# A change to a kernel

A Trainium2 kernel in raw Bass. Each change is traced through the code before it is run; then its result is given, and at the end why.

## The inputs

From the reference program:

~~~python
D_MODEL = 1024
BATCH = 1
SEQ = 128
DEPTH = 2
DEC_BATCH = 1
DEC_SEQ = 256
PAST_LEN = 128
GRID_W = 64
N_MIX = (DEPTH + 1) // 2
N_CONV = DEPTH // 2
MLA_HEADS = 8
MLA_NOPE = 64
MLA_ROPE = 32
MLA_V = 64
Q_LORA = 384
KV_LORA = 256
ROPE_BASE = 10000.0
Q_BLOCK = 128
RET_HEADS = 8
RET_DK = 64
RET_DV = 64
RET_CHUNK = 128
EVEN_SPLITS = (Q_LORA, KV_LORA, MLA_ROPE, RET_HEADS * RET_DK, RET_HEADS * RET_DK,
               RET_HEADS * RET_DV, RET_HEADS * RET_DV)
IN_EVEN = sum(EVEN_SPLITS)
MIX_WIDTH = MLA_HEADS * MLA_V + RET_HEADS * RET_DV
CONV_W = 3
D_FF = 2816
N_EXPERTS = 8
TOP_K = 2
D_FF_EXPERT = 2816
ALPHA = (2.0 * DEPTH) ** 0.25
BETA = (8.0 * DEPTH) ** -0.25
kernel_name = 'hybrid_mla_retention_shortconv_diffusion_step'
~~~

The reference program's inputs, by name, type and shape:

~~~text
x_prompt: float32 [1, 128, 1024]
x_sample: float32 [1, 256, 1024]
c: float32 [1, 1024]
cache_ckv: float32 [1, 1, 128, 256]
cache_kpe: float32 [1, 1, 128, 32]
state_ret_fwd: float32 [1, 1, 8, 64, 64]
state_ret_bwd: float32 [1, 1, 8, 64, 64]
c_ctx: float32 [1024]
w_mod: float32 [2, 1024, 6144]
b_mod: float32 [2, 6144]
ln_g: float32 [2, 2, 1024]
ln_b: float32 [2, 2, 1024]
w_in_mix: float32 [1, 1024, 2720]
q_a_gain: float32 [1, 384]
kv_a_gain: float32 [1, 256]
w_q_b: float32 [1, 384, 768]
w_kv_b: float32 [1, 256, 1024]
ret_decay_fwd: float32 [1, 8]
ret_decay_bwd: float32 [1, 8]
w_out_mix: float32 [1, 1024, 1024]
w_in_conv: float32 [1, 1024, 3072]
conv_w: float32 [1, 3, 1024]
w_out_conv: float32 [1, 1024, 1024]
ffn_gate: float32 [1, 1024, 2816]
ffn_up: float32 [1, 1024, 2816]
ffn_down: float32 [1, 2816, 1024]
router_w: float32 [1, 1024, 8]
router_b: float32 [1, 8]
exp_gate: float32 [1, 8, 1024, 2816]
exp_up: float32 [1, 8, 1024, 2816]
exp_down: float32 [1, 8, 2816, 1024]
~~~

## The kernel

This version passes the check below. Parts that the changes do not touch are left out, as marked.

~~~python
from contextlib import ExitStack
import numpy as np
import concourse.bass as bass
from concourse import mybir
from concourse.bass import ds
F32 = mybir.dt.float32
F32R = mybir.dt.float32r
I32 = mybir.dt.int32
ALU = mybir.AluOpType
ACT = mybir.ActivationFunctionType
AX = mybir.AxisListType.X
P = 128
D = 1024
KD = D // P
TILES = 3
T_ALL = TILES * P
# ... lines 17 to 22 left out
N_EXP = 8
# ... lines 24 to 34 left out
RAW = 3
SPLIT = 3
AHEAD = 2
PAIR = 256
PAIRS = FF // PAIR
# ... lines 40 to 45 left out
FFN_UNITS = 3 * PAIRS
GATHER_AT = FFN_UNITS - 5
# ... lines 48 to 63 left out
def _stream():
    out, at = [], {}
    def add(name, n, key=None):
        at[name if key is None else (name, key)] = len(out)
# ... lines 68 to 96 left out
STREAM, AT = _stream()
U_MOE = len(STREAM)
# ... lines 99 to 102 left out
def expert_unit(u):
    return U_MOE + u
R_COND, R_QG, R_CONVW, R_BMOD = 0, 16, 19, 43
def _constants():
    i = np.arange(P, dtype=np.float32)
    row, col = i[:, None], i[None, :]
    parts = {}
    parts["ident"] = np.eye(P, dtype=np.float32)
    parts["iota"] = np.broadcast_to(col, (P, P)).astype(np.float32)
    sel = np.zeros((P, 2, P), np.float32)
    sel[[0, 32], 0] = 1.0
    sel[[64, 96], 1] = 1.0
    parts["selrow"] = sel.reshape(P, -1)
# ... lines 116 to 121 stand in the diff
        c = np.ones((TILES, P, 2 * n), np.float32)
        s = np.zeros((TILES, P, 2 * n), np.float32)
        c[1:] = np.repeat(cos, 2, axis=1).reshape(2, P, 2 * n)
# ... lines 125 to 137 left out
    at, cols = 0, {}
# ... lines 139 to 145 left out
def weight_unit(w, n, expert=None):
    def halves(mat, c0, width, k0, nk):
        half = (nk + 1) // 2
        src = mat.rearrange("(k p) n -> p k n", p=P)
        return [(b - a, src[:, k0 + a:k0 + b, c0:c0 + width]) for a, b in ((0, half), (half, nk))]
    def rows(mat, k0):
        src = mat.rearrange("(k p) n -> p k n", p=P)
        return [(1, src[:, k0 + a:k0 + a + 1, :]) for a in (0, 1)]
    def ffn(gate, up, down, i):
        for phase in (0, 1):
            pairs, downs = PHASE_PAIRS[phase], PHASE_DOWN[phase]
            if i < 2 * len(pairs):
                chunk = CHUNK_PAIRS[PHASE_CHUNKS[phase][i // 4]]
                c, k0 = chunk[0] * PAIR, 4 * (i % 2)
                if len(chunk) == 2:
                    return halves((gate, up)[i % 4 // 2], c, WIDE, k0, 4)
                return [(4, m.rearrange("(k p) n -> p k n", p=P)[:, k0:k0 + 4, c:c + PAIR]) for m in (gate, up)]
            i -= 2 * len(pairs)
            if i < len(downs):
                return rows(down, 2 * pairs[0] + 2 * i)
            i -= len(downs)
# ... lines 167 to 170 left out
        layer, v, half = MOD_CHUNKS[key]
# ... lines 172 to 186 left out
def unit_parts(n):
    name, key, _ = STREAM[n] if n < U_MOE else ("moe", None, 0)
# ... lines 189 to 192 left out
def build(nc, t, outs):
    ctx = ExitStack()
    with ctx:
        sems = {}
        def sem(name):
            if name not in sems:
                sems[name] = ctx.enter_context(nc.semaphore(name))
            return sems[name]
        KB = 1024
# ... lines 202 to 205 left out
        at = [base + 64]
# ... lines 207 to 211 left out
        def place(name, shape, dtype, where, offset=0):
            return nc.alloc_sbuf_tensor_at(name, shape, dtype, offset=where + offset)
        def own(name, shape, dtype=F32):
            words = int(np.prod(shape[1:]))
            return place(name, shape, dtype, region((words * 4 + 31) // 32 * 32))
# ... lines 217 to 220 left out
        X = place("X", [P, TILES, D], F32, R_X)
        R_H, R_G, R_P, R_Y = region(24 * KB), region(24 * KB), region(36 * KB), region(12 * KB)
        R_S = region(9 * KB)
# ... lines 224 to 235 left out
        small = own("small", [P, 64])
# ... lines 237 to 239 left out
        def cst(name):
            a, b = CONST_AT[name]
            return const[:, a:b]
        ident = cst("ident")
# ... lines 244 to 246 left out
        qnT = [place(f"qnT_{x}", [P, KQ, T_ALL], F32R, R_P, ret_cols + o * tile_bytes) for x, o in (("hi", 1), ("lo", 2))]
# ... lines 248 to 277 left out
        gT = [place(f"gT_{x}", [P, KD, T_ALL], F32R, R_G, o * KB) for x, o in (("hi", 0), ("lo", 12))]
# ... lines 279 to 282 left out
        m4_mid = [place(f"m4_mid_{x}", [P, 512], F32R, R_P, o * tile_bytes) for x, o in (("hi", 2), ("lo", 1))]
# ... lines 284 to 288 left out
        conv_y = place("conv_y", [P, 2, T_ALL], F32, R_P, 31 * KB)
        hfT = place("hfT", [P, KD, T_ALL], F32, R_P, 0)
        rt = place("rt", [P, 12, TILES, N_EXP], F32, R_P, 24 * KB)
        mix = [place(f"mix_{x}", [P, TILES, HD], F32, R_Y, o * KB) for x, o in (("att", 0), ("ret", 6))]
        Y = place("Y", [P, TILES, D], F32, R_Y)
# ... lines 294 to 303 stand in the diff
        kv_gain = place("kv_gain", [P, KV_LORA], F32, R_S, 1 * KB)
        junk = place("junk", [P, Q_LORA], F32, R_G, 3 * KB)
        prod_dense = place("prod_dense", [P, 3, WIDE], F32, R_G, 18 * KB)
        prod_exp = place("prod_exp", [P, 2, WIDE], F32, R_S)
# ... lines 308 to 318 stand in the diff
        stats = own("stats", [P, TILES, 2, 6])
        mv = own("mv", [P, TILES, 4])
        den = own("den", [P, TILES, HEADS])
        mx = own("mx", [P, 2, 2])
        ps = ctx.enter_context(nc.psum_tensor("ps", [P, 8, 512], F32))
        block = ctx.enter_context(nc.Block())
        def val(k, per, e):
            return k if e is None else e * per + k
        def act_split(act, n, e=None):
            s = n % SPLIT
            if n >= SPLIT:
                act.wait_ge(sem("w_used"), val(n - SPLIT + 1, FFN_UNITS, e))
            for part, cols in enumerate(unit_parts(n)):
                act.wait_ge(sem(f"raw_landed{n % RAW}_{part}"), val(16 * (n // RAW + 1), 16 * FFN_UNITS // RAW, e))
                nc.scalar.copy(w_hi[:, s, cols], raw[:, n % RAW, cols]).then_inc(sem("w_hi_ready"), 1)
        def dve_split(dve, n, e=None):
            s = n % SPLIT
            for part, cols in enumerate(unit_parts(n)):
                dve.wait_ge(sem("w_hi_ready"), val(2 * n + part + 1, 2 * FFN_UNITS, e))
                nc.vector.tensor_tensor(w_lo[:, s, cols], raw[:, n % RAW, cols], w_hi[:, s, cols].bitcast(F32),
                                        ALU.subtract).then_inc(sem("w_ready"), 1)
        def splitter(one):
            done = [0]
            def upto(n, ahead=AHEAD):
                while done[0] < min(n + ahead + 1, U_MOE + AHEAD + 1):
                    one(done[0])
                    done[0] += 1
            return upto
        class Routed:
            def __init__(self, eng, kind, name):
# ... lines 349 to 382 stand in the diff
                nc.switch_bb(f"{name}_next{e}")
        def split_in_loop(eng, one, u, e):
            if u + AHEAD < FFN_UNITS:
# ... lines 386 to 389 left out
        class Weights:
            def __init__(self, pe, n, e=None):
                pe.wait_ge(sem("w_ready"), val(2 * n + 2, 2 * FFN_UNITS, e))
                self.hi, self.lo = w_hi[:, n % SPLIT, :], w_lo[:, n % SPLIT, :]
            def used(self, ins):
                ins.then_inc(sem("w_used"), 1)
# ... lines 396 to 411 left out
        def _(sp):
            def load(n, e=None):
                for (nk, src), (part, cols) in zip(weight_unit(t, n, e), enumerate(unit_parts(n))):
                    if n >= RAW:
                        parts = part + 1 if cols.stop <= unit_parts(n - RAW)[part].stop else 2
                        sp.wait_ge(sem("w_ready"), val(2 * (n - RAW) + parts, 2 * FFN_UNITS, e))
                    dst = raw[:, n % RAW, cols].rearrange("p (k n) -> p k n", k=nk)
                    sp.dma_start(dst, src).then_inc(sem(f"raw_landed{n % RAW}_{part}"), 16)
            def rows(at, n, part, src, name="rows_in"):
# ... lines 421 to 447 left out
        def _(pool):
            step = [0]
            def chain(ins):
                step[0] += 1
                ins.then_inc(sem("pool_step"), 1)
                pool.wait_ge(sem("pool_step"), step[0])
            def get(dst, src, name):
                pool.dma_start(dst, src).then_inc(sem(name), 16)
            pool.wait_ge(sem("w_used"), 3)
            get(X[:, 0, :], t["x_prompt"][0], "x_in")
            get(X[:, 1:3, :], t["x_sample"][0].rearrange("(t p) d -> p t d", p=P), "x_in")
            pool.wait_ge(sem("w_used"), 2 * len(MOD_FIRST))
# ... lines 460 to 469 left out
            pool.tensor_tensor(small[:, 8:14], small[:, 0:6], cst("mhalf")[:, 0:6], ALU.pow).then_inc(sem("rms_pow"), 1)
# ... lines 471 to 494 left out
            for i in range(TILES):
                pool.wait_ge(sem("hn_var"), i + 1)
                pool.tensor_tensor(small[:, 24:32], small[:, 16:24], cst("mhalf"), ALU.pow).then_inc(sem("hn_pow"), 1)
            for k in range(4):
                layer, sub = k // 2, k % 2
# ... lines 500 to 512 stand in the diff
                    get(gate_bias[:, :], t["b_mod"][nl][nv * D:(nv + 1) * D].unsqueeze(0).broadcast_to([P, D]), "gbias_in")
                for i in range(TILES):
                    if k == 3 and i == 2:
                        pool.wait_ge(sem("x_ready"), TILES * k + 1)
                        pool.wait_ge(sem("ln_rows_in"), 32 * (k + 1))
                        chain(pool.tensor_tensor(X[:, 0, :], X[:, 0, :], last_rows[:, 0, :], ALU.mult))
                        pool.tensor_tensor(X[:, 0, :], X[:, 0, :], last_rows[:, 1, :], ALU.add).then_inc(sem("y_ready0"), 1)
                    pool.wait_ge(sem("ln_var"), TILES * k + i + 1)
                    pool.tensor_tensor(mv[:, i, 3:4], mv[:, i, 2:3], cst("mhalf")[:, 0:1], ALU.pow).then_inc(sem("ln_pow"), 1)
                if k == 2:
                    get(gate_bias_last[:, :], t["b_mod"][1][5 * D:6 * D].unsqueeze(0).broadcast_to([P, D]), "gbias_in")
                    get(rank_tab[:, :, :], t["ranks"].rearrange("p (a n) -> p a n", a=2), "ranks_in")
            pool.wait_ge(sem("small_out"), 16 * 4)
        @block.tensor
        def _(pe):
            mm = nc.tensor.matmul
            pending = []
            def mod_products(g, halves=(0, 1)):
# ... lines 531 to 535 left out
                for half in halves:
                    w = Weights(pe, AT["mod", g] + half)
                    for k in range(4):
                        kc, cols = 4 * half + k, slice(k * 512, (k + 1) * 512)
# ... lines 540 to 542 left out
            def mod_post(g, conds=(0, 1)):
# ... lines 544 to 548 left out
                if g in GATES:
                    pe.wait_ge(sem("selrow_ready"), 1)
                    pe.wait_ge(sem("m4_lo"), GATES.index(g) + 1)
                    hi, lo = gate_parts(g)
# ... lines 553 to 575 left out
            def turn_x(k, tiles=range(TILES)):
                for i in tiles:
                    if k:
                        pe.wait_ge(sem("x_ready"), TILES * (k - 1) + i + 1)
                    for half in (0, 1):
                        for j in range(4):
                            kc = 4 * half + j
# ... lines 583 to 590 left out
            pe.wait_ge(sem("rows_in"), 16 * 6)
# ... lines 592 to 926 left out
            def ffn(src, unit, tiles, e, before_unit=lambda u: None, before_tile=lambda u, i: None,
# ... lines 928 to 948 left out
                for phase in (0, 1):
# ... lines 950 to 992 left out
                    for d_ in down(prodT, PHASE_DOWN[phase], lambda j, u=u: unit(u + j), acc, tiles, phase == 0 or not single,
                                   phase == 1 or not single, ready, e, by_tile=e is None and phase == 1,
                                   between=between):
# ... lines 996 to 1014 left out
            ffn(hT, dense_unit, TILES, None, dense_mods, dense_input, after_phase=dense_phase,
                between=lambda: turn_x(2, (0,)))
# ... lines 1017 to 1041 left out
            def ready_conv(k):
                if k == 0:
                    pe.wait_ge(sem("by_lo"), KD)
            for g in MOD_LAST:
                mod_products(g)
            for _ in down(byT, [2] * 4, lambda j: U_OUT1 + j, all_banks, TILES, True, True, ready_conv, by_tile=True,
                          between=lambda: turn_x(3, (0,))):
# ... lines 1049 to 1070 left out
                   rt[:, 0, 0:TILES - lag, :], start=lag == 0, stop=lag == TILES - 1)
            for j in range(TILES):
                last = mm(ps[:, 6, 3 * N_EXP:4 * N_EXP], rank_tab[:, 1, :], rt[:, 0, j, :], start=j == 0, stop=j == TILES - 1)
            last.then_inc(sem("ranks_out"), 1)
# ... lines 1075 to 1080 stand in the diff
                    cols = slice(half * 512, half * 512 + 512)
                    for x in (0, 1):
                        for i in range(TILES):
# ... lines 1084 to 1112 stand in the diff
            mod_post(MOD_LAST[1], (1,))
# ... lines 1114 to 1174 stand in the diff
            step = [0]
            def chain(ins):
                step[0] += 1
                ins.then_inc(sem("act_step"), 1)
                act.wait_ge(sem("act_step"), step[0])
            def mod_copy(g):
                act.wait_ge(sem("w_used"), AT["mod", g] + 2)
                dst = gate_parts(g)[0] if g in GATES else mod_sums(g)
                nc.scalar.copy(dst, ps[:, 6, :]).then_inc(sem("m4_ready"), 1)
# ... lines 1184 to 1188 left out
            def modulate(norm, shift, scale, dst=None):
                for n in range(2 * TILES):
# ... lines 1191 to 1207 left out
                    if dst is None:
                        act.wait_ge(sem("hf_ready"), done + 1)
                        nc.scalar.copy(hT[0][:, 4 * half:4 * half + 4, cols], out).then_inc(sem("hT_hi"), 1)
# ... lines 1211 to 1226 left out
                act.wait_ge(sem("w_used"), n + 1)
# ... lines 1228 to 1260 left out
                    act.wait_ge(sem("w_used"), done + 1)
# ... lines 1262 to 1284 left out
                    act.wait_ge(sem("w_used"), AT["proj", (RET_CHUNKS[chunk], half)] + 1)
# ... lines 1286 to 1353 left out
            def ffn(unit, tiles, e, splits, after_phase):
                pairs0, chunks0 = (0, 0) if e is None else (PAIRS, CHUNKS)
                per, per_chunk = (None, None) if e is None else (PAIRS, CHUNKS)
                prod = hidden(e)
                def hidden_hi(c):
                    act.wait_ge(sem("pT_turned"), val(pairs0 + c + 1, per, e))
                    k = 2 * (c - PHASE_PAIRS[0 if c < 6 else 1][0])
                    for i in range(tiles):
                        b = (7 if i == 2 else 6) if tiles == 3 else 6 + c % 2
                        o = (i % 2) * PAIR
                        last = nc.scalar.copy(prodT[0][:, k:k + 2, i * P:(i + 1) * P],
                                              ps[:, b, o:o + PAIR].rearrange("p (j n) -> p j n", j=2))
                    last.then_inc(sem("pT_hi"), 1)
                u = 0
                for phase in (0, 1):
                    waiting = []
                    for c in PHASE_CHUNKS[phase]:
                        wide = len(CHUNK_PAIRS[c]) == 2
                        for q in range(4 if wide else 2):
                            splits(u)
                            u += 1
                            if waiting:
                                hidden_hi(waiting.pop(0))
                            if q == 1:
                                act.wait_ge(sem("w_used"), val(unit(u - 1) + 1, FFN_UNITS, e))
                                n = WIDE if wide else PAIR
                                for i in range(tiles):
                                    last = nc.scalar.activation(prod[i][:, 0:n], ps[:, i, 0:n], ACT.Silu)
                                last.then_inc(sem("sg_ready"), 1)
                        waiting = list(CHUNK_PAIRS[c])
                    for d_ in range(len(PHASE_DOWN[phase])):
                        splits(u)
                        u += 1
                        if waiting:
                            hidden_hi(waiting.pop(0))
                    after_phase(phase, u)
            def dense_phase(phase, u):
                if phase == 0:
                    act.wait_ge(sem("w_used"), dense_unit(u - 1) + 1)
# ... lines 1393 to 1406 left out
            for f in range(4):
                for third in range(3):
                    unit = AT["conv", (f, third)]
                    split(unit)
                    for j in (0, 1):
# ... lines 1412 to 1414 left out
                        else:
                            act.wait_ge(sem("w_used"), unit + 1)
                        if third == 0:
                            if f:
                                act.wait_ge(sem("z_ready"), 2 * (f - 1) + j + 1)
                            nc.scalar.copy(conv_c[:, j, :], ps[:, m % 6, 0:T_ALL]).then_inc(sem("conv_c_in"), 1)
                        if third == 2:
                            act.wait_ge(sem("by_ready"), 2 * f + j + 1)
                            nc.scalar.copy(byT[0][:, 2 * f + j, :], conv_y[:, j, :]).then_inc(sem("by_hi"), 1)
# ... lines 1424 to 1428 left out
            split(U_MOE)
            act.wait_ge(sem("folded"), 3)
            modulate(3, 6, 7, dst=hfT)
            for n in range(2 * TILES):
# ... lines 1433 to 1491 stand in the diff
            step = [0]
            tt, ts = nc.vector.tensor_tensor, nc.vector.tensor_scalar
            stt = nc.vector.scalar_tensor_tensor
            def chain(ins):
                step[0] += 1
                ins.then_inc(sem("dve_step"), 1)
                dve.wait_ge(sem("dve_step"), step[0])
            def mod_out(g, conds=(0, 1)):
                layer, v, half = MOD_CHUNKS[g]
                posts = MOD_POSTS[MOD_ORDER.index(g)]
                if v % 3 == 2:
                    if g in GATES:
                        hi, lo = gate_parts(g)
                        dve.wait_ge(sem("m4_ready"), MOD_ORDER.index(g) + 1)
                        tt(lo, ps[:, 6, :], hi.bitcast(F32), ALU.subtract).then_inc(sem("m4_lo"), 1)
# ... lines 1507 to 1514 left out
                else:
# ... lines 1516 to 1519 left out
                    slot = 4 * layer + 2 * (v // 3) + v % 3
                    stt(mod_col[:, slot, 4 * half:4 * half + 4, :], src, float(v % 3), b, ALU.add, ALU.add).then_inc(sem("post_done"), 1)
# ... lines 1522 to 1539 left out
            def full_rows(k, i):
                rows = ln_rows if k < 2 else ln_rows_late
# ... lines 1542 to 1552 left out
            def layer_norm(k, summed, ready):
# ... lines 1554 to 1601 left out
                        dve.wait_ge(sem("w_used"), last_unit + 1)
# ... lines 1603 to 1812 left out
            def ffn(unit, tiles, e, splits, after_phase):
                pairs0, chunks0 = (0, 0) if e is None else (PAIRS, CHUNKS)
                per, per_chunk = (None, None) if e is None else (PAIRS, CHUNKS)
                prod = hidden(e)
                def hidden_lo(c):
                    dve.wait_ge(sem("pT_hi"), val(pairs0 + c + 1, per, e))
                    k = 2 * (c - PHASE_PAIRS[0 if c < 6 else 1][0])
                    for i in range(tiles):
                        b = (7 if i == 2 else 6) if tiles == 3 else 6 + c % 2
                        o = (i % 2) * PAIR
                        last = tt(prodT[1][:, k:k + 2, i * P:(i + 1) * P],
                                  ps[:, b, o:o + PAIR].rearrange("p (j n) -> p j n", j=2),
                                  prodT[0][:, k:k + 2, i * P:(i + 1) * P].bitcast(F32), ALU.subtract)
                    last.then_inc(sem("pT_lo"), 1)
                u = 0
                for phase in (0, 1):
                    waiting = []
                    for c in PHASE_CHUNKS[phase]:
                        wide = len(CHUNK_PAIRS[c]) == 2
                        for _ in range(4 if wide else 2):
                            splits(u)
                            u += 1
                            if waiting:
                                hidden_lo(waiting.pop(0))
                        waiting = list(CHUNK_PAIRS[c])
                        dve.wait_ge(sem("sg_ready"), val(chunks0 + c + 1, per_chunk, e))
                        dve.wait_ge(sem("w_used"), val(unit(u - 1) + 1, FFN_UNITS, e))
                        for i in range(tiles):
                            up = ps[:, tiles + i, :] if wide else ps[:, i, PAIR:2 * PAIR]
                            n = WIDE if wide else PAIR
                            last = tt(prod[i][:, 0:n], prod[i][:, 0:n], up, ALU.mult)
                        last.then_inc(sem("prod_ready"), 1)
                    for d_ in range(len(PHASE_DOWN[phase])):
                        splits(u)
                        u += 1
                        if waiting:
                            hidden_lo(waiting.pop(0))
                    after_phase(phase, u)
            def dense_phase(phase, u):
                if phase == 0:
                    dve.wait_ge(sem("w_used"), dense_unit(u - 1) + 1)
# ... lines 1854 to 1880 left out
            for f in range(4):
                for third in range(3):
                    unit = AT["conv", (f, third)]
                    split(unit)
                    for j in (0, 1):
# ... lines 1886 to 1892 left out
                                dve.wait_ge(sem("w_used"), unit + 1)
# ... lines 1894 to 1904 left out
                        elif third == 2:
                            if j == 0:
                                dve.wait_ge(sem("conv_out"), 3 * f + third + 1)
                            else:
                                dve.wait_ge(sem("w_used"), unit + 1)
                            tt(conv_y[:, j, :], bank[:, 0:T_ALL], conv_y[:, j, :], ALU.mult).then_inc(sem("by_ready"), 1)
                            dve.wait_ge(sem("by_hi"), k + 1)
                            tt(byT[1][:, k, :], conv_y[:, j, :], byT[0][:, k, :].bitcast(F32), ALU.subtract).then_inc(sem("by_lo"), 1)
# ... lines 1913 to 1925 left out
            for u in range(4):
                split(U_OUT1 + u, AHEAD if u < 3 else 1)
            layer_norm(2, acc, sums_ready(2, U_OUT1 + 3))
# ... lines 1929 to 1936 stand in the diff
            b8 = lambda ap: ap.unsqueeze(1).broadcast_to([P, TILES, N_EXP])
            dve.wait_ge(sem("rtr_in"), 32)
            chain(tt(R(1), ps[:, 6, 0:24].rearrange("p (i n) -> p i n", i=TILES), b8(rt_bias[:, :]), ALU.add))
            m1, m2, ix = small[:, 32:35], small[:, 36:39], small[:, 40:43]
# ... lines 1941 to 1949 left out
            tt(R(0), R(3), R(5), ALU.add).then_inc(sem("chosen"), 1)
            dve.wait_ge(sem("chosen"), 1)
            tt(small[:, 0:TILES], m2, m1, ALU.subtract).then_inc(sem("chosen_max"), 1)
            for n in range(2 * TILES):
                i, q = n // 2, n % 2
                dve.wait_ge(sem("Ht_hi"), n + 1)
                tt(H_tok[1][:, i, q * 512:(q + 1) * 512], ps[:, n, :],
                   H_tok[0][:, i, q * 512:(q + 1) * 512].bitcast(F32), ALU.subtract).then_inc(sem("Ht_lo"), 1)
            dve.wait_ge(sem("ranks_out"), 1)
            chain(nc.vector.memset(posm[:, :, N_EXP:], -1.0))
            pm = posm[:, :, 0:N_EXP]
# ... lines 1961 to 1963 left out
            def select(g, s, column):
                for i in range(TILES):
                    last = ts(sel[:, i, :], cst("iota"), float(s * P), posm[:, i, column], ALU.add, ALU.is_equal)
                last.then_inc(sem("sel_ready"), 1)
            def gathered_lo(g, bank, s):
                for half in (0, 1):
                    cols = slice(s * P, (s + 1) * P)
# ... lines 1971 to 2048 stand in the diff
    import concourse.bacc as bacc
    from concourse.bass_utils import run_bass_kernel_spmd
    nc = bacc.Bacc("TRN2", target_bir_lowering=False, num_devices=1)
    arrays = {k: np.ascontiguousarray(v) for k, v in inputs.items()}
# ... lines 2053 to 2066 left out
~~~

## The check

Each version is built for the chip and then run in the instruction-level simulator with its race detector on. The run must end, and the outputs must be finite and agree with the reference within bounds. A version can fail by a data race, a semaphore race, a deadlock, NaN or inf, wrong values, a read of memory that it has not written, or a refusal by the build. The simulator fills memory that was never written with NaN and refuses most reads of bytes that still belong to an earlier tile.

## Change 1, to the kernel above

~~~diff
--- before.py
+++ after.py
@@ -116,6 +116,8 @@
     parts["selcol"] = np.ascontiguousarray(sel[:, :, 0])
     parts["decay_at"] = np.stack([i + 1, P - 1 - i, i, P - i], 1)
     parts["rank8"] = np.broadcast_to(100.0 - np.arange(8, dtype=np.float32), (P, 8)).astype(np.float32)
+    parts["row8"] = np.broadcast_to(T_ALL * np.arange(8, dtype=np.float32), (P, 8)).astype(np.float32)
+    parts["token"] = np.stack([i + P * n for n in range(TILES)], 1)
     parts["mhalf"] = np.full((P, 8), -0.5, np.float32)
     def tables(cos, sin):
         n = cos.shape[1]
@@ -294,10 +296,12 @@
         mixT = [place(f"mixT_{x}", [P, KD, T_ALL], F32R, R_H, o * KB) for x, o in (("hi", 0), ("lo", 12))]
         kNT = [place("kNT_hi", [P, 4, 4 * P], F32R, R_S), place("kNT_lo", [P, 4, 4 * P], F32R, R_X)]
         mask_c = place("mask_c", [P, 4, P], F32, R_S, 4 * KB)
-        y_st = [place(f"y_{x}", [P, 4, PAIR], F32R, R_P, o * KB) for x, o in (("hi", 0), ("lo", 4))]
-        y_last = [gT[0][:, 4 * x:4 * x + 4, P:T_ALL] for x in (0, 1)]
-        g_rows = place("g_rows", [P, KD, T_ALL], F32, R_G, 12 * KB)[:, 0:4, P:T_ALL]
-        g_rows_more = place("g_rows_more", [P, 4, PAIR], F32, R_P, 8 * KB)
+        g_rows = place("g_rows", [P, D], F32, R_S, 4608)
+        g_rows_more = place("g_rows_more", [P, D], F32, R_P, 14 * KB)
+        h_full = place("h_full", [P, TILES, D], F32, R_P, 0)
+        y_two = place("y_two", [P, TILES, D], F32, R_H, 8 * KB)
+        h_dram = nc.dram_tensor("h_rows", [T_ALL, D], F32).ap()
+        y_dram = nc.dram_tensor("y_rows", [N_EXP * T_ALL, D], F32).ap()
         E = place("E", [P, 2, 3 * P], F32, R_Y, 6 * KB)
         ET = place("ET", [P, 2, 3 * P], F32, R_Y, 9 * KB)
         ckv_c = place("ckv_c", [P, KV_LORA], F32, R_S, 0)
@@ -308,11 +312,12 @@
         prod_exp_more = place("prod_exp_more", [P, 1, WIDE], F32, R_COND_T, 1536)
         sel = place("sel", [P, TILES, P], F32R, R_COND_T)
         ret_s = place("ret_s", [P, 2, 4, P], F32, R_S)
-        selT = place("selT", [P, 3, T_ALL], F32R, R_S, 4608)
         rank_tab = place("rank_tab", [P, 2, P], F32, R_P, 26 * KB)
         ln_rows_late = place("ln_rows_late", [P, 2, D], F32, R_P, 27 * KB)
         posm = own("posm", [P, TILES, N_EXP + 1])
-        comb = own("comb", [P, TILES, N_EXP + 1])
+        wt = own("wt", [P, 2, TILES])
+        y_at = own("y_at", [P, 2, TILES], I32)
+        row_at = own("row_at", [P, 1], I32)
         counts = own("counts", [P, N_EXP], I32)
         rtr_w = own("rtr_w", [P, KD, N_EXP])
         rt_bias = own("rt_bias", [P, N_EXP])
@@ -349,34 +354,34 @@
                 self.eng, self.kind, self.name = eng, kind, name
                 self.entry = eng.mark_branch_hint_location()
                 self.counts = [eng.alloc_register(f"{name}_count{e}") for e in range(N_EXP)]
-                self.behind = [eng.alloc_register(f"{name}_{what}") for what in ("tiles", "scatters")]
+                self.behind = [eng.alloc_register(f"{name}_{what}") for what in ("tiles", "parts")]
                 for e in range(N_EXP):
                     eng.reg_load(self.counts[e], counts[0:1, e:e + 1])
                 for reg in self.behind:
                     eng.reg_mov(reg, 0)
             def so_far(self):
                 return (self.eng.snap(self.behind[0], min_val=0, max_val=3 * N_EXP),
-                        self.eng.snap(self.behind[1], min_val=0, max_val=6 * N_EXP))
+                        self.eng.snap(self.behind[1], min_val=0, max_val=3 * N_EXP))
             def add(self, tiles):
                 self.eng.reg_add(self.behind[0], self.behind[0], tiles)
-                self.eng.reg_add(self.behind[1], self.behind[1], (1, 4, 6)[tiles - 1])
+                self.eng.reg_add(self.behind[1], self.behind[1], (0, 2, 3)[tiles - 1])
             def by_tiles(self, e, expert):
                 eng, name = self.eng, self.name
-                count, (tiles0, scat0) = self.counts[e], self.so_far()
+                count, (tiles0, parts0) = self.counts[e], self.so_far()
                 way = eng.br_lt(count, P + 1, on_true=f"{name}_one{e}", on_false=f"{name}_more{e}")
                 if e == 0:
                     way.branch_hint(self.entry)
                 with nc.body(f"{name}_one{e}", valid_engines=[self.kind]):
                     past = eng.mark_branch_hint_location()
-                    expert(1, e, tiles0, scat0)
+                    expert(1, e, tiles0, parts0)
                     self.add(1)
                     eng.br(f"{name}_next{e}").branch_hint(past)
                 with nc.body(f"{name}_more{e}", valid_engines=[self.kind]):
                     with eng.If(eng.snap(count, min_val=0, max_val=T_ALL) < 2 * P + 1):
-                        expert(2, e, tiles0, scat0)
+                        expert(2, e, tiles0, parts0)
                         self.add(2)
                     with eng.Else():
-                        expert(3, e, tiles0, scat0)
+                        expert(3, e, tiles0, parts0)
                         self.add(3)
                     eng.nop()
                     eng.br(f"{name}_next{e}")
@@ -500,13 +505,25 @@
                 if k == 0:
                     pool.wait_ge(sem("mix_ready"), TILES)
                 elif k == 3:
-                    pool.wait_ge(sem("gathers_done"), 1)
+                    pool.wait_ge(sem("h_landed"), 16)
+                    for e in range(1, N_EXP):
+                        pool.wait_ge(sem("row_ready"), e)
+                        pool.indirect_dma_start(g_rows[:, :], None, h_dram, bass.IndirectOffsetOnAxis(row_at[:, 0:1], 0)
+                                                ).then_inc(sem("rows_landed"), 16)
+                    pool.wait_ge(sem("w_used"), U_MOE + (N_EXP - 1) * FFN_UNITS + 1)
                 else:
                     pool.wait_ge(sem("x_full"), TILES * k)
                     if k == 2:
                         pool.wait_ge(sem("by_lo"), KD)
                 for j, name in enumerate(("ln_g", "ln_b")):
                     get((ln_rows, ln_rows, ln_rows_late, last_rows)[k][:, j, :], t[name][layer, sub].unsqueeze(0).broadcast_to([P, D]), "ln_rows_in")
+                if k == 3:
+                    pool.wait_ge(sem("y_at_ready"), 1)
+                    pool.wait_ge(sem("y_all"), 1)
+                    for i in range(TILES):
+                        for r, y in enumerate((Y, y_two)):
+                            pool.indirect_dma_start(y[:, i, :], None, y_dram, bass.IndirectOffsetOnAxis(y_at[:, r, i:i + 1], 0)
+                                                    ).then_inc(sem(f"y_in{i}"), 16)
                 if k < 2:
                     nl, nv = ((0, 5), (1, 2))[k]
                     pool.wait_ge(sem("post_done"), MOD_POSTS[GATE_PLACE[k] + 2])
@@ -1075,6 +1092,7 @@
             mod_post(MOD_LAST[0], (1,))
             pe.wait_ge(sem("Ht_hi"), 2 * TILES)
             pe.wait_ge(sem("Ht_lo"), 2 * TILES)
+            pe.wait_ge(sem("h_in"), 2 * TILES)
             def gather(g, bank):
                 pe.wait_ge(sem("sel_ready"), g + 1)
                 for half in (0, 1):
@@ -1084,29 +1102,20 @@
                             last = mm(ps[:, bank + half, :], sel[:, i, :], H_tok[x][:, i, cols],
                                       start=x + i == 0, stop=x == 1 and i == TILES - 1)
                     last.then_inc(sem("g_out"), 1)
+            def next_rows(g, bank):
+                pe.wait_ge(sem("sel_ready"), g + 1)
+                for i in range(TILES):
+                    last = mm(ps[:, bank, 0:1], sel[:, i, :].bitcast(F32), cst("token")[:, i:i + 1],
+                              start=i == 0, stop=i == TILES - 1)
+                last.then_inc(sem("g_out"), 2)
             def turn_rows(g, bank, rows):
                 for half in (0, 1):
                     pe.wait_ge(sem("g_in"), g * 2 + 2)
                     for k in range(4):
                         kc = 4 * half + k
                         last = nc.tensor.transpose(ps[:, bank + half, k * P:(k + 1) * P],
-                                                   rows[:, kc // 2, kc % 2 * P:(kc % 2 + 1) * P], ident)
+                                                   rows[:, kc * P:(kc + 1) * P], ident)
                     last.then_inc(sem("g_turned"), 1)
-            def turn_selection(bank):
-                for i in range(TILES):
-                    last = nc.tensor.transpose(ps[:, bank, i * P:(i + 1) * P], sel[:, i, :].bitcast(F32), ident)
-                last.then_inc(sem("selT_out"), 1)
-            def scatter(q, bank, slot, y, steps):
-                if 0 in steps:
-                    pe.wait_ge(sem("yst_lo"), q + 1)
-                for m in steps:
-                    i, half = m // 2, m % 2
-                    pe.wait_ge(sem("y_added"), q * 6 + (m + 5))
-                    out = ps[:, bank + m % 2, :].rearrange("p (a n) -> p a n", a=2)
-                    for x in (0, 1):
-                        last = mm(out, selT[:, slot, i * P:(i + 1) * P], y[x][:, 2 * half:2 * half + 2, :],
-                                  start=x == 0, stop=x == 1)
-                    last.then_inc(sem("y_out"), 1)
             gather(0, 4)
             mod_post(MOD_LAST[1], (0,))
             turn_rows(0, 4, g_rows)
@@ -1114,61 +1123,41 @@
             pe.wait_ge(sem("counts_ready"), 1)
             route = Routed(pe, mybir.EngineType.PE, "pe")
             pe.wait_ge(sem("post_done"), MOD_POSTS[-1])
-            def expert(tiles, e, tiles0, scat0):
+            def expert(tiles, e, tiles0, parts0):
                 bank = 6 if tiles == 3 else 4
-                pe.wait_ge(sem("y_added"), scat0 * 6 + 6)
                 pe.wait_ge(sem("g_hi"), tiles0 * 2 + 2)
                 pe.wait_ge(sem("g_lo"), tiles0 * 2 + 2)
-                if e == 0:
-                    pe.nop().then_inc(sem("y_out"), 6)
                 if tiles > 1:
                     if e:
-                        scatter(scat0, bank, 0, y_last, range(6))
-                        pe.wait_ge(sem("y_added"), scat0 * 6 + 12)
-                    turn_selection(bank)
+                        pe.wait_ge(sem("y_staged"), tiles0)
                     for s in range(1, tiles):
                         g = tiles0 + s
-                        pe.wait_ge(sem("selT_ready"), g)
                         gather(g, bank)
                         turn_rows(g, bank, g_rows_more)
                         pe.wait_ge(sem("g_hi"), g * 2 + 2)
                         pe.wait_ge(sem("g_lo"), g * 2 + 2)
-                        turn_selection(bank)
                 def between(u):
-                    if tiles == 1 and u < 3:
-                        if e:
-                            scatter(scat0, bank, 0, y_last, range(2 * u, 2 * u + 2))
-                    elif tiles == 1 and u == 4:
-                        pe.wait_ge(sem("y_added"), scat0 * 6 + 12)
-                        turn_selection(bank)
+                    if e and tiles == 1 and u == 2:
+                        pe.wait_ge(sem("y_staged"), tiles0)
                     elif e == N_EXP - 1:
                         pass
-                    elif u == GATHER_AT:
-                        pe.wait_ge(sem("selT_ready"), tiles0 + tiles)
+                    elif u == (GATHER_AT if tiles == 3 else GATHER_AT - 2):
                         if tiles == 3:
                             pe.wait_ge(sem("pT_lo"), val(PAIRS + PAIRS, PAIRS, e))
-                        else:
-                            pe.wait_ge(sem("y_added"), scat0 * 6 + (6 * (tiles if tiles > 1 else 0) + 12))
-                        gather(tiles0 + tiles, bank)
+                        next_rows(tiles0 + tiles, bank)
                     elif u == GATHER_AT + 2:
+                        pe.wait_ge(sem("rows_landed"), 16 * (e + 1))
                         turn_rows(tiles0 + tiles, bank, g_rows)
-                def scatters(phase):
+                def sums_out(phase):
                     if tiles == 1:
                         return
                     if phase == 0:
-                        pe.wait_ge(sem("selT_ready"), tiles0 + tiles)
-                    elif e < N_EXP - 1:
-                        pe.wait_ge(sem("g_hi"), (tiles0 + tiles) * 2 + 2)
-                        pe.wait_ge(sem("g_lo"), (tiles0 + tiles) * 2 + 2)
-                    for s in range(tiles - phase):
-                        scatter(scat0 + (1 + phase * tiles + s), bank, tiles - 1 - s, y_st, range(6))
-                ffn(gT, expert_unit, tiles, e, after_unit=between, after_phase=scatters)
+                        pe.wait_ge(sem("y_part"), parts0 + tiles)
+                    else:
+                        pe.wait_ge(sem("y_staged"), tiles0 + (tiles - 1))
+                ffn(gT, expert_unit, tiles, e, after_unit=between, after_phase=sums_out)
             for e in range(N_EXP):
                 route.by_tiles(e, expert)
-            total = route.so_far()[1]
-            pe.wait_ge(sem("y_added"), total * 6 + 6)
-            pe.nop().then_inc(sem("gathers_done"), 1)
-            scatter(total, 4, 0, y_last, range(6))
         @block.scalar
         def _(act):
             split = splitter(lambda n: act_split(act, n))
@@ -1433,59 +1422,61 @@
                 i, q = n // 2, n % 2
                 act.wait_ge(sem("Ht_turned"), n + 1)
                 nc.scalar.copy(H_tok[0][:, i, q * 512:(q + 1) * 512], ps[:, n, :]).then_inc(sem("Ht_hi"), 1)
+            for n in (4, 5, 0, 1, 2, 3):
+                i, q = n // 2, n % 2
+                nc.scalar.copy(h_full[:, i, q * 512:(q + 1) * 512], ps[:, n, :]).then_inc(sem("h_in"), 1)
+            act.wait_ge(sem("h_in"), 2 * TILES)
+            act.dma_start(h_dram.rearrange("(i p) n -> p i n", p=P), h_full[:, :, :]).then_inc(sem("h_landed"), 16)
             act.wait_ge(sem("chosen_max"), 1)
             nc.scalar.activation(small[:, 8:8 + TILES], small[:, 0:TILES], ACT.Exp).then_inc(sem("gate_exp"), 1)
             def rows_in(g, bank, rows):
                 for half in (0, 1):
                     act.wait_ge(sem("g_out"), g * 2 + (half + 1))
-                    nc.scalar.copy(rows[:, 2 * half:2 * half + 2, :],
-                                   ps[:, bank + half, :].rearrange("p (a n) -> p a n", a=2)).then_inc(sem("g_in"), 1)
+                    nc.scalar.copy(rows[:, 512 * half:512 * half + 512], ps[:, bank + half, :]).then_inc(sem("g_in"), 1)
             def gathered_hi(g, bank, s):
                 for half in (0, 1):
                     act.wait_ge(sem("g_turned"), g * 2 + (half + 1))
                     nc.scalar.copy(gT[0][:, 4 * half:4 * half + 4, s * P:(s + 1) * P],
                                    ps[:, bank + half, :].rearrange("p (k n) -> p k n", k=4)).then_inc(sem("g_hi"), 1)
-            def selection_in(g, bank, slot):
-                act.wait_ge(sem("selT_out"), g + 1)
-                nc.scalar.copy(selT[:, slot, :], ps[:, bank, 0:T_ALL]).then_inc(sem("selT_ready"), 1)
             rows_in(0, 4, g_rows)
             gathered_hi(0, 4, 0)
+            act.wait_ge(sem("h_landed"), 16)
             act.wait_ge(sem("counts_ready"), 1)
             route = Routed(act, mybir.EngineType.Activation, "act")
-            def expert(tiles, e, tiles0, scat0):
+            def expert(tiles, e, tiles0, parts0):
                 bank = 6 if tiles == 3 else 4
                 if tiles > 1:
-                    selection_in(tiles0, bank, tiles - 1)
                     for s in range(1, tiles):
                         g = tiles0 + s
                         rows_in(g, bank, g_rows_more)
                         gathered_hi(g, bank, s)
-                        selection_in(g, bank, tiles - 1 - s)
                 def splits(u):
                     split_in_loop(act, act_split, u, e)
-                    if tiles == 1 and u == 5:
-                        selection_in(tiles0, bank, 0)
-                    elif e == N_EXP - 1:
-                        pass
-                    elif u == GATHER_AT + 1:
-                        rows_in(tiles0 + tiles, bank, g_rows)
-                    elif u == GATHER_AT + 3:
+                    if u == GATHER_AT + 3 and e < N_EXP - 1:
                         gathered_hi(tiles0 + tiles, bank, 0)
                 def stage(phase, u):
                     if tiles == 1 and phase == 0:
                         return
-                    act.wait_ge(sem("w_used"), val(expert_unit(u), FFN_UNITS, e))
+                    if e and (tiles == 1 or phase == 0):
+                        act.wait_ge(sem("y_landed"), tiles0 * 16)
+                    if tiles == 1 or phase == 0:
+                        act.wait_ge(sem("w_used"), val(expert_unit(u), FFN_UNITS, e))
                     for s in range(tiles):
-                        last = phase == 1 and s == tiles - 1
-                        if not last:
-                            act.wait_ge(sem("y_out"), (scat0 + (1 + phase * tiles + s)) * 6)
-                        b = 2 if tiles == 1 else 2 * s
-                        nc.scalar.copy((y_last if last else y_st)[0][:, :, :],
-                                       ps[:, b:b + 2, :].rearrange("p h (a n) -> p (h a) n", a=2)).then_inc(sem("yst_hi"), 1)
+                        out = Y[:, s, :].rearrange("p (a n) -> p a n", a=2)
+                        if phase == 0:
+                            nc.scalar.copy(out, ps[:, 2 * s:2 * s + 2, :]).then_inc(sem("y_part"), 1)
+                            continue
+                        if tiles == 1:
+                            nc.scalar.copy(out, ps[:, 2:4, :]).then_inc(sem("y_staged"), 1)
+                        act.wait_ge(sem("y_staged"), tiles0 + (s + 1))
+                        at = e * T_ALL + s * P
+                        act.dma_start(y_dram[at:at + P, :], Y[:, s, :]).then_inc(sem("y_landed"), 16)
                 ffn(expert_unit, tiles, e, splits, stage)
             for e in range(N_EXP):
                 route.by_tiles(e, expert)
                 split_in_loop(act, act_split, FFN_UNITS, e)
+            act.wait_ge(sem("y_landed"), route.so_far()[0] * 16)
+            act.nop().then_inc(sem("y_all"), 1)
         @block.vector
         def _(dve):
             split = splitter(lambda n: dve_split(dve, n))
@@ -1929,8 +1920,6 @@
             split(U_MOE)
             mod_out(MOD_LAST[0], (0,))
             full_rows(2, 0)
-            for m in range(6):
-                nc.vector.memset(Y[:, m // 2, (m % 2) * 512:(m % 2) * 512 + 512], 0.0).then_inc(sem("y_added"), 1)
             dve.wait_ge(sem("logits_out"), 1)
             R = lambda j: rt[:, j, :, :]
             per_tile = lambda ap: ap.unsqueeze(2).broadcast_to([P, TILES, N_EXP])
@@ -1971,78 +1960,68 @@
                     dve.wait_ge(sem("g_hi"), g * 2 + (half + 1))
                     tt(gT[1][:, 4 * half:4 * half + 4, cols], ps[:, bank + half, :].rearrange("p (k n) -> p k n", k=4),
                        gT[0][:, 4 * half:4 * half + 4, cols].bitcast(F32), ALU.subtract).then_inc(sem("g_lo"), 1)
-            def add_scatter(q, bank, column, steps):
-                for m in steps:
-                    i, half = m // 2, m % 2
-                    y = Y[:, i, half * 512:half * 512 + 512]
-                    dve.wait_ge(sem("y_added"), q * 6 + (m + 1))
-                    dve.wait_ge(sem("y_out"), q * 6 + (m + 1))
-                    stt(y, ps[:, bank + m % 2, :], comb[:, i, column], y, ALU.mult, ALU.add).then_inc(sem("y_added"), 1)
             select(0, 0, slice(0, 1))
             mod_out(MOD_LAST[0], (1,))
             nc.vector.tensor_copy(counts[:, :], R(1)[:, 0, :]).then_inc(sem("counts_ready"), 1)
             dve.wait_ge(sem("gate_exp"), 1)
-            ex, w1 = small[:, 8:11], small[:, 16:19]
-            chain(ts(w1, ex, 1.0, None, ALU.add))
-            chain(nc.vector.reciprocal(w1, w1))
-            chain(tt(ex, ex, w1, ALU.mult))
-            chain(tt(R(3), R(3), per_tile(w1), ALU.mult))
-            chain(tt(R(5), R(5), per_tile(ex), ALU.mult))
-            chain(nc.vector.memset(comb[:, :, 0:1], 0.0))
-            chain(tt(comb[:, :, 1:N_EXP + 1], R(3), R(5), ALU.add))
+            ex = small[:, 8:11]
+            chain(ts(wt[:, 0, :], ex, 1.0, None, ALU.add))
+            chain(nc.vector.reciprocal(wt[:, 0, :], wt[:, 0, :]))
+            chain(tt(wt[:, 1, :], ex, wt[:, 0, :], ALU.mult))
+            chain(tt(R(2), pm, b8(cst("row8")), ALU.add))
+            for r, one in enumerate((R(3), R(5))):
+                chain(tt(R(6 + r), R(2), one, ALU.mult))
+                chain(nc.vector.tensor_reduce(small[:, 16 + 4 * r:16 + 4 * r + TILES], R(6 + r), AX, ALU.add))
+                chain(nc.vector.tensor_copy(y_at[:, r, :], small[:, 16 + 4 * r:16 + 4 * r + TILES]))
+            dve.nop().then_inc(sem("y_at_ready"), 1)
             mod_out(MOD_LAST[1])
             gathered_lo(0, 4, 0)
             dve.wait_ge(sem("counts_ready"), 1)
             route = Routed(dve, mybir.EngineType.DVE, "dve")
-            def expert(tiles, e, tiles0, scat0):
+            def expert(tiles, e, tiles0, parts0):
                 bank = 6 if tiles == 3 else 4
-                if e == 0:
-                    dve.wait_ge(sem("y_out"), 6)
-                    dve.nop().then_inc(sem("y_added"), 6)
-                    dve.nop().then_inc(sem("yst_lo"), 1)
                 if tiles > 1:
-                    if e:
-                        add_scatter(scat0, bank, slice(e, e + 1), range(6))
                     for s in range(1, tiles):
                         g = tiles0 + s
-                        dve.wait_ge(sem("selT_out"), g)
+                        dve.wait_ge(sem("g_out"), g * 2)
                         select(g, s, slice(e, e + 1))
                         gathered_lo(g, bank, s)
                 def splits(u):
                     if e == 0 and 1 <= u < TILES:
                         full_rows(2, u)
-                    if e and tiles == 1 and 1 <= u < 4:
-                        add_scatter(scat0, bank, slice(e, e + 1), range(2 * u - 2, 2 * u))
                     split_in_loop(dve, dve_split, u, e)
+                    g, at = tiles0 + tiles, (GATHER_AT if tiles == 3 else GATHER_AT - 2)
                     if e == N_EXP - 1:
                         pass
-                    elif u == GATHER_AT - 1:
-                        dve.wait_ge(sem("selT_out"), tiles0 + tiles)
-                        select(tiles0 + tiles, 0, slice(e + 1, e + 2))
+                    elif u == at - 1:
+                        dve.wait_ge(sem("g_out"), g * 2)
+                        select(g, 0, slice(e + 1, e + 2))
+                    elif u == at + 1:
+                        if e:
+                            dve.wait_ge(sem("rows_landed"), 16 * e)
+                        dve.wait_ge(sem("g_out"), g * 2 + 2)
+                        nc.vector.tensor_copy(row_at[:, :], ps[:, bank, 0:1]).then_inc(sem("row_ready"), 1)
+                        dve.nop().then_inc(sem("g_in"), 2)
                     elif u == GATHER_AT + 3:
-                        gathered_lo(tiles0 + tiles, bank, 0)
+                        gathered_lo(g, bank, 0)
                 def way_back(phase, u):
-                    if tiles == 1 and phase == 0:
+                    if tiles == 1 or phase == 0:
                         return
+                    dve.wait_ge(sem("w_used"), val(expert_unit(u), FFN_UNITS, e))
                     for s in range(tiles):
-                        q = scat0 + (1 + phase * tiles + s)
-                        last = phase == 1 and s == tiles - 1
-                        y = y_last if last else y_st
-                        b = 2 if tiles == 1 else 2 * s
-                        dve.wait_ge(sem("yst_hi"), q if tiles > 1 else scat0 + 1)
-                        tt(y[1][:, :, :], ps[:, b:b + 2, :].rearrange("p h (a n) -> p (h a) n", a=2),
-                           y[0][:, :, :].bitcast(F32), ALU.subtract).then_inc(sem("yst_lo"), 1)
-                        if not last:
-                            add_scatter(q, bank, slice(e + 1, e + 2), range(6))
+                        dve.wait_ge(sem("y_part"), parts0 + (s + 1))
+                        y = Y[:, s, :].rearrange("p (a n) -> p a n", a=2)
+                        tt(y, ps[:, 2 * s:2 * s + 2, :], y, ALU.add).then_inc(sem("y_staged"), 1)
                 ffn(expert_unit, tiles, e, splits, way_back)
             for e in range(N_EXP):
                 route.by_tiles(e, expert)
                 split_in_loop(dve, dve_split, FFN_UNITS, e)
-            total = route.so_far()[1]
-            def last_scatter(i):
-                add_scatter(total, 4, slice(N_EXP, N_EXP + 1), (2 * i, 2 * i + 1))
-                dve.wait_ge(sem("y_added"), total * 6 + (2 * i + 8))
-            layer_norm(3, lambda i: Y[:, i, :].rearrange("p (a n) -> p a n", a=2), last_scatter)
+            def combined(i):
+                y = Y[:, i, :]
+                dve.wait_ge(sem(f"y_in{i}"), 32)
+                chain(ts(y, y, wt[:, 0, i:i + 1], None, ALU.mult))
+                chain(stt(y, y_two[:, i, :], wt[:, 1, i:i + 1], y, ALU.mult, ALU.add))
+            layer_norm(3, lambda i: Y[:, i, :].rearrange("p (a n) -> p a n", a=2), combined)
 _OUTS = [((1, 128, 1024), "float32"), ((1, 256, 1024), "float32"), ((1, 1, 128, 256), "float32"),
          ((1, 1, 128, 32), "float32"), ((1, 1, 8, 64, 64), "float32"), ((1, 1, 8, 64, 64), "float32")]
 def kernel(**inputs):
~~~

### Trace

1. Hunks in order.
- Constants: `row8` (384·e) and `token` (row index per tile) added.
- Buffers: `y_st`, `y_last`, `selT`, `comb` go. New: `g_rows` [P,1024] at R_S+4608, `g_rows_more` at R_P+14 KB, `h_full` at R_P+0, `y_two` at R_H+8 KB, DRAM `h_dram`, `y_dram`, and `wt`, `y_at`, `row_at`.
- `Routed`: the second counter counts parts (0, 2, 3).
- Pool: at k == 3, seven indirect gathers into `g_rows` (`h_landed`, `row_ready`, `rows_landed`), a `w_used` wait in place of `gathers_done`, six gathers from `y_dram` (`y_at_ready`, `y_all`, `y_in{i}`).
- PE: waits `h_in`; `next_rows` writes `ps[:, bank, 0:1]` and adds 2 to `g_out`; `turn_selection` and `scatter` go; waits on `y_staged`, `y_part`, `rows_landed`.
- ACT: copies banks 0..5 to `h_full`, DMA to `h_dram`; `stage` writes `Y` and DMAs it to `y_dram` (`y_landed`, `y_all`).
- DVE: `Y` memset goes; `wt`, `y_at` computed; `row_at` copy; `way_back` adds PSUM into `Y`; `combined`.

2. Space. `g_rows` covers R_S bytes 4608..8704 of 9216; `prod_exp` (2·512·4) ends at 4096. `h_full` covers R_P 0..12 KB, `g_rows_more` 14..18 KB, below `rt` at 24 KB. `y_two` covers R_H 8..20 KB of 24. All fit.

3. New ACT copies. Do they meet another engine on a bank? The lines, following the `Ht_hi` loop:
`for n in (4, 5, 0, 1, 2, 3):`
`nc.scalar.copy(h_full[:, i, q * 512:(q + 1) * 512], ps[:, n, :]).then_inc(sem("h_in"), 1)`
No wait stands in this loop. ACT passed `Ht_turned` ≥ 6 in the loop above, so the PE writes of banks 0..5 are complete. The other reader is DVE:
`dve.wait_ge(sem("Ht_hi"), n + 1)`
`tt(H_tok[1][...], ps[:, n, :], H_tok[0][...].bitcast(F32), ALU.subtract).then_inc(sem("Ht_lo"), 1)`
In the passing code ACT reads bank n, raises `Ht_hi` to n+1, and only then DVE reads bank n: one order per bank.

4. Running it. ACT reads banks 0..5 (`Ht_hi` 1..6), then bank 4, 5, 0, 1, 2, 3 at once. DVE's read of bank 4 is released by `Ht_hi` = 5, bank 5 by `Ht_hi` = 6. ACT's second read of bank 4 is the instruction after the one that raises 6. ACT does not wait on `Ht_lo`; DVE's loop does not wait on `h_in`. DVE reaches its loop only after `logits_out` and the routing chain, a moment unrelated to ACT's copies. So on all six banks, all 128 partitions, an ACT read and a DVE read have no semaphore between them in either direction. The Trainium skill, "PSUM — Partial Sum Buffer", states that two engines on one bank × quadrant at once raise a collision error, a ScalarE read against a VectorE read included, and that such accesses need guarding by bank. `pe.wait_ge(sem("h_in"), 2 * TILES)` protects only PE's later writes, `gather(0, 4)` first. This is an unordered PSUM bank pair in straight-line code.

5. `h_full` over `hfT`. Both sit at R_P+0, 12 KB. PE reads `hfT` in left-out lines; the transposes behind `Ht_turned` ≥ 6 are covered. The router matmuls end in `logits_out`, which ACT does not wait on here; their order against `Ht_turned` is in left-out lines.

6. `h_dram`. ACT waits `h_in` ≥ 6 before its DMA; Pool waits `h_landed` ≥ 16 before the first gather. All 384 rows are written, and `token` sums give rows 0..383, with 0 for an empty slot. Write precedes read.

7. `y_at_ready`. `dve.nop().then_inc(sem("y_at_ready"), 1)` is a sequencer increment, but each `chain` before it waits on `dve_step` raised by the copy itself, so both `y_at` halves are complete. The index for a token at position p of expert e is p + 384·e, at most 3071, inside 8·384 rows. The `posm` lines are left out.

8. Next-expert rows, tiles == 1, e = 0, g = 1. `gather(0, 4)` leaves `g_out` = 2. DVE at u = at−1 waits 2 and rewrites `sel`. PE at u = GATHER_AT−2 waits `sel_ready` ≥ 2, writes bank 4, `g_out` goes 2 → 4. DVE waits 4, copies to `row_at` (int32 in SBUF, legal), `row_ready` = 1. Pool gathers, `rows_landed` = 16. PE waits 16·1 and `g_in` ≥ 4, then turns. For e = 6: `row_ready` 7, `rows_landed` 112 = 16·7; DVE waits 96 before overwriting `row_at`. Only one gather is in flight per count, since gather e+1 needs `row_ready`, which follows that wait.

9. The nop on `g_in`. `dve.nop().then_inc(sem("g_in"), 2)` follows the `row_at` copy with no completion wait; the PSUM page warns that such an increment can fire while the engine instruction is in flight. PE's transposes into bank 4 come after `pe.wait_ge(sem("rows_landed"), 16 * (e + 1))`, which rests on `row_ready`, attached to the copy. That wait orders the bank. The `g_in` value itself: ACT raised it to 2 before PE's `turn_rows(0)`, which precedes `g_out` = 4, so the increments are ordered.

10. Overwriting `g_rows`. The gather for expert e+1 follows `row_ready`, after `next_rows`, which PE issues after the previous `turn_rows` transposes; matmuls complete in program order on PE, so the old rows are read first.

11. Bank reuse after removing `y_added` waits. ACT stages banks 2:4 into `Y[:, 0]`; PE waits `y_staged` ≥ tiles0 at u == 2 of the next expert. Whether unit 3 is the first writer of banks 2, 3 sits in the left-out PE `ffn`. For tiles > 1, `y_part` ≥ parts0 + tiles frees the banks after phase 0 and `y_staged` ≥ tiles0 at entry frees them after phase 1.

12. `Y` and `y_landed`. ACT waits tiles0·16 before rewriting `Y`: the total of all DMAs issued so far, so it means all landed. `y_all` follows the wait for the full total. `Y` is first written by the copy, so the memset is not missed. Pool gathers only rows of chosen positions, inside tiles that were stored. `y_in{i}` ≥ 32 is the total of its two DMAs.

13. Order on Pool. The `w_used` value U_MOE + 7·FFN_UNITS + 1 is reached in the last expert's first unit, which needs no later Pool action. `y_all` precedes `ln_var` for k = 3, which follows `y_in`. No cycle appears.

14. Weighing. The counts of steps 7 to 13 agree, and the new operands are legal. Step 4 shows a missing order that does not depend on routing: ACT's second reads of banks 4, 5, 0..3 against DVE's `Ht_lo` reads of the same banks. It comes before any expert code and ranks first; step 5 is a possible second race at the same place. The forecast is a race report on a PSUM bank, less certain if the detector lets two reads stand.

Verdict before the run: it fails with a data race (chance of passing: 33 in 100).

### Result

The version failed with a data race.

~~~text
PsumBankConflict: PSUM bank conflict (core 0): Activation READ(ps) and the earlier DVE READ(ps) both use PSUM bank 4, partitions 0-31, and nothing orders them: the earlier instruction is DVE instruction #737 and engine Activation is only synchronized with DVE instructions through #711.
Prior Instruction I-38371 : DVE TensorTensor wait:S[Ht_hi]>=5 out=[dt.float32r@H_lo_81_set+2048:[[3072, 128], [1, 512]]] in=[dt.float32@ps_set+2048:[[4096, 128], [1, 512]], dt.float32@H_hi_80_set+2048:[[3072, 128], [1, 512]]] op=AluOpType.subtract  update:S[Ht_lo]++1
Current Instruction I-30701 : ACT TensorCopy out=[dt.float32@h_full_137_set+2048:[[3072, 128], [1, 512]]] in=[dt.float32@ps_set+2048:[[4096, 128], [1, 512]]]  update:S[h_in]++1
~~~

## Trying a fix

Step 4 found this fault: DVE #737 is the `Ht_lo` read of bank 4 (`Ht_hi` >= 5), the Activation read is the unguarded `h_full` copy, and Activation knows DVE only through #711. The copy must wait for that bank's `Ht_lo`, on every bank.

~~~diff
--- before.py
+++ after.py
@@ -1425,4 +1425,5 @@
             for n in (4, 5, 0, 1, 2, 3):
                 i, q = n // 2, n % 2
+                act.wait_ge(sem("Ht_lo"), n + 1)
                 nc.scalar.copy(h_full[:, i, q * 512:(q + 1) * 512], ps[:, n, :]).then_inc(sem("h_in"), 1)
             act.wait_ge(sem("h_in"), 2 * TILES)
~~~

`Ht_lo` reaches n + 1 only when DVE has read bank n, so all six pairs are ordered. That loop also follows `logits_out`, which likely settles step 5. DVE needs only `Ht_hi` there, already raised, so no printed cycle appears. No count or space changes. The expert handoffs, the indirect gathers and the early `last_rows` load have not been reached yet, and one of them may hide a second fault; the printed counts agree, so passing is favoured. Chance of passing: 71 in 100.

The patched version passed the check.

The run confirms that waiting on `Ht_lo` orders the two reads of each bank, and the patched version, not run on a chip, passes the check. This cures the fault and keeps the whole change. It gives up most of the overlap of ScalarE's second reads with VectorE's subtractions: the copy of bank 4, first in the loop, waits until banks 0 to 4 are subtracted and may still run beside the subtraction of bank 5, and the other copies come after all six subtractions. The forecast's remark on step 5 partly rests on left-out lines.

## Why change 1 failed

The rule comes from the Trainium skill, "PSUM — Partial Sum Buffer": two engines must not access one bank and quadrant at the same time, a read against a read included. In the passing kernel ScalarE read each of these banks once in this section, and `Ht_hi` placed VectorE's read after it. By that page a chip is harmed whenever the two reads overlap: a collision error and mostly wrong data for the readers (not run).

The trace in hindsight. The forecast of a data race was right, and steps 3 and 4 decided it. The result settles the doubt in step 14: the detector rejects two engines' unordered reads of one bank and quadrant.

Steps 5, 7 and 11 rested in part on left-out lines. The overlap of `h_full` and `hfT` from step 5 stands in the patched version as well. There the new wait places the copies after `logits_out`, since VectorE waits on it before its subtractions; other readers of `hfT` may stand in left-out lines. The nop on `g_in` from step 9 also remains. Step 12's claim that Pool gathers only stored rows of `y_dram` agrees with the pass, for the routing that the check's inputs gave.

To carry over. When a change adds a second reader of a PSUM bank on an engine whose semaphore has already released another engine onto that bank, check that a semaphore orders the new read and the other engine's access to the same bank and quadrant, in one direction or the other. Here the new read waits on the other engine's completion count; a new read that completes before the release would be ordered as well. Two reads need this order as much as a read and a write do.
